# A change to a kernel

A Trainium2 kernel in raw Bass. Each change is traced through the code before it is run; then its result is given, and at the end why.

## The inputs

From the reference program:

~~~python
D_MODEL = 1024
BATCH = 1
SEQ = 512
DEPTH = 2
GRID_W = 64
CTX_LEN = 256
N_Q_HEADS = 8
N_KV_HEADS = 2
Q_PER_KV = N_Q_HEADS // N_KV_HEADS
HEAD_DIM = 64
WINDOW = 128
ATTN_BLOCK = WINDOW
ROPE_THETA = 10000.0
FNET_GROUPS = 4
FNET_GROUP_DIM = 128
ATTN_WIDTH = N_Q_HEADS * HEAD_DIM
KV_WIDTH = N_KV_HEADS * HEAD_DIM
FNET_WIDTH = FNET_GROUPS * FNET_GROUP_DIM
AB_IN_WIDTH = ATTN_WIDTH + 2 * KV_WIDTH + FNET_WIDTH
AB_OUT_WIDTH = ATTN_WIDTH + FNET_WIDTH
SGU_GROUPS = 8
SGU_GROUP_DIM = 128
SGU_WIDTH = SGU_GROUPS * SGU_GROUP_DIM
SGU_CHUNK = 128
PEER_HEADS = 8
PEER_NKEYS = 128
PEER_TOPK = 16
PEER_KEY_DIM = 256
PEER_EXPERTS = PEER_NKEYS * PEER_NKEYS
PEER_BLOCK = 128
N_MOD = 6
N_EVEN = (DEPTH + 1) // 2
N_ODD = DEPTH // 2
RMS_EPS = 1e-6
NEG_INF = -1e30
kernel_name = "hybrid_dit_swa_fnet_sgu_peer"
_drawn_inputs = setup_inputs
def setup_inputs(seed: int = 0) -> dict:
    key = jax.random.key(seed)
    ks = jax.random.split(key, 21)
    D = D_MODEL
    def nrm(k, shape, s):
        return jax.random.normal(k, shape, jnp.float32) * s
    return {
        "x": nrm(ks[0], (BATCH, SEQ, D), 1.0),
        "c": nrm(ks[1], (BATCH, D), 1.0),
        "ctx": nrm(ks[2], (BATCH, CTX_LEN, D), 1.0),
        "c_ctx": nrm(ks[3], (D,), 1.0),
        "ada_w": nrm(ks[4], (DEPTH, D, N_MOD * D), 0.3 * D ** -0.5),
        "ada_b": nrm(ks[5], (DEPTH, N_MOD * D), 0.02),
        "norm_mix_w": 1.0 + nrm(ks[6], (DEPTH, D), 0.02),
        "norm_ffn_w": 1.0 + nrm(ks[7], (DEPTH, D), 0.02),
        "ab_w_in": nrm(ks[8], (N_EVEN, D, AB_IN_WIDTH), D ** -0.5),
        "ab_w_out": nrm(ks[9], (N_EVEN, AB_OUT_WIDTH, D), AB_OUT_WIDTH ** -0.5),
        "attn_sink": nrm(ks[10], (N_EVEN, N_Q_HEADS), 0.5),
        "gs_w_in": nrm(ks[11], (N_ODD, D, 2 * SGU_WIDTH), D ** -0.5),
        "gs_norm_w": 1.0 + nrm(ks[12], (N_ODD, SGU_WIDTH), 0.02),
        "gs_w_s": nrm(ks[13], (N_ODD, SGU_GROUPS, SGU_CHUNK, SGU_CHUNK), SGU_CHUNK ** -0.5),
        "gs_b_s": 1.0 + nrm(ks[14], (N_ODD, SGU_GROUPS, SGU_CHUNK), 0.1),
        "gs_w_out": nrm(ks[15], (N_ODD, SGU_WIDTH, D), SGU_WIDTH ** -0.5),
        "peer_w_q": nrm(ks[16], (DEPTH, D, PEER_HEADS * PEER_KEY_DIM), D ** -0.5),
        "peer_keys": nrm(ks[17], (DEPTH, PEER_HEADS, 2, PEER_NKEYS, PEER_KEY_DIM // 2), (PEER_KEY_DIM // 2) ** -0.5),
        "peer_u": nrm(ks[18], (DEPTH, PEER_EXPERTS, D), D ** -0.5),
        "peer_v": nrm(ks[19], (DEPTH, PEER_EXPERTS, D), 1.0),
        "norm_out_w": 1.0 + nrm(ks[20], (D,), 0.02),
    }
def setup_inputs(seed=0):
    import zlib
    import numpy as np
    out = dict(_drawn_inputs(seed))
    spreads = {}
    factors = {'ctx': 3.51,
     'c_ctx': 2.764,
     'norm_mix_w': 5.601,
     'attn_sink': 8.0,
     'gs_norm_w': 8.0,
     'gs_b_s': 3.606,
     'norm_out_w': 2.95}
    for name, (base, spread) in spreads.items():
        noise = np.random.default_rng([zlib.crc32(name.encode()), seed]).standard_normal(out[name].shape)
        drawn = base * np.exp(spread * noise) if base else spread * noise
        out[name] = __import__('jax').numpy.asarray(drawn.astype(out[name].dtype))
    for name, factor in factors.items():
        out[name] = (out[name] * factor).astype(out[name].dtype)
    return out
~~~

## The kernel

This version passes the check below. Parts that the changes do not touch are left out, as marked.

~~~python
from contextlib import ExitStack
import numpy as np
import concourse.bass as bass
from concourse import mybir
F32 = mybir.dt.float32
F32R = mybir.dt.float32r
BF16 = mybir.dt.bfloat16
U32 = mybir.dt.uint32
ALU = mybir.AluOpType
ACT = mybir.ActivationFunctionType
AX = mybir.AxisListType
P = 128
D = 1024
KD = D // P
SEQ = 512
# ... lines 16 to 19 left out
N_MOD = 6
# ... lines 21 to 25 left out
FG = 4
SGU_G = 8
PH, NKEYS, TOPK = 8, 128, 16
HS = 2 * PH
HK = PH * TOPK
TG = 8
FETCHED = 2
LATER = 3
PICKED = FETCHED * P
# ... lines 35 to 41 left out
SMALL_ROWS = 64
ADA_ROWS = N_MOD * KD
class Lay:
    def __init__(self, nc, tag, at, size):
        self.nc, self.tag, self.at, self.end = nc, tag, at, at + size
    def sb(self, name, shape, dt=F32):
        size = mybir.dt.size(dt)
        for n in shape[1:]:
            size *= n
        got = self.nc.alloc_sbuf_tensor_at(f"{self.tag}_{name}", shape, dt, offset=self.at)
        self.at += -(-size // 32) * 32
        assert self.at <= self.end, (name, self.at, self.end)
        return got
class Room:
    def __init__(self, nc, tag):
        self.nc, self.tag, self.stack, self.sems = nc, tag, ExitStack(), []
# ... lines 58 to 66 left out
    def sb(self, name, shape, dt=F32):
        return self.stack.enter_context(self.nc.sbuf_tensor(f"{self.tag}_{name}", shape, dt))
    def ps(self, name, shape, dt=F32):
        return self.stack.enter_context(self.nc.psum_tensor(f"{self.tag}_{name}", shape, dt))
    def sem(self, name):
        self.sems.append(self.nc.alloc_semaphore(f"{self.tag}_{name}"))
# ... lines 73 to 83 stand in the diff
    nc.tensor.matmul(out, w_hi, x_hi, start=first, stop=False)
    nc.tensor.matmul(out, w_hi, x_lo, start=False, stop=False)
    return nc.tensor.matmul(out, w_lo, x_hi, start=False, stop=last)
class Modulations:
# ... lines 88 to 91 left out
    def __init__(self, nc, room, t, ada):
        self.nc, self.tiles, self.ada = nc, t["ada_tiles"], ada
        self.cond = room.sb("cond", [P, KD, self.COL])
        self.pick = room.sb("pick", [P, 2])
        self.bias = room.sb("bias", [P, DEPTH * ADA_ROWS])
        self.raw = [room.sb(f"raw{j}", [P, KD, D]) for j in range(2)]
        self.flat = room.sb("flat", [P, D])
        self.bank = room.ps("bank", [P, 512])
        self.s_in = [room.sem(f"vector_in{j}") for j in range(2)]
        self.s_mm, self.s_flat, self.s_taken = (room.sem(n) for n in ("vector_mm", "vector_flat", "vector_taken"))
    def load(self, sp, v):
        for j in range(0, KD, 2):
            sp.dma_start(self.raw[v % 2][:, j:j + 2, :], self.tiles[v][:, j:j + 2, :]).then_inc(self.s_in[v % 2], 16)
# ... lines 105 to 117 left out
    def multiply(self, pe, step):
        v, part = self.FIRST + step // self.STEPS, step % self.STEPS
        if part == 0:
            pe.wait_ge(self.s_in[v % 2], 64 * (v // 2 + 1))
# ... lines 122 to 129 left out
    def keep(self, act, step):
        v, part = self.FIRST + step // self.STEPS, step % self.STEPS
        if part < 2:
            act.wait_ge(self.s_mm, self.STEPS * v + part + 1)
            act.activation(self.flat[:, part * 512:(part + 1) * 512], self.bank[:, :], ACT.Copy).then_inc(self.s_flat, 1)
# ... lines 135 to 138 left out
    def take_vector(self, dve, v):
        dve.wait_ge(self.s_mm, self.STEPS * v + 3)
        at = slice(v * KD, (v + 1) * KD)
# ... lines 142 to 145 left out
def front_phase(nc, t, xT, small, ident, ones, eps, iota, hi, lo, ring, mods, kvcT, mixT, mod,
                split_at, mix_at):
    TILES, ROPED, KV = 6 + FG, 5, 4
    with Room(nc, "front") as r:
# ... lines 150 to 163 left out
        w_hi = [r.sb(f"w_hi{j}", [P, KD, P], F32R) for j in range(2)]
        w_lo = [r.sb(f"w_lo{j}", [P, KD, P], F32R) for j in range(2)]
# ... lines 166 to 172 left out
        s_rows, s_x, s_ctx, s_turn, s_col, s_clear, s_cond, s_pick = (
            r.sem(n) for n in ("rows", "x_in", "ctx_in", "turn", "col", "clear", "cond", "pick"))
        s_tables, s_set = r.sem("tables"), r.sem("set")
        s_square, s_pair, s_sum, s_std, s_rstd, s_gain, s_low = (
            r.sem(x) for x in ("square", "pair", "sum", "std", "rstd", "gain", "low"))
        s_x_scaled, s_x_moved, s_c_scaled, s_c_moved, s_c_low = (
            r.sem(x) for x in ("x_scaled", "x_moved", "c_scaled", "c_moved", "c_low"))
        s_w = [r.sem(f"w_in{j}") for j in range(2)]
        s_hi, s_lo, s_mm, s_out, s_kv, s_kept = (
            r.sem(x) for x in ("w_hi", "w_lo", "multiplied", "taken", "kv", "kv_taken"))
        s_swap, s_sin, s_cos, s_add = (r.sem(x) for x in ("swapped", "sin", "cos", "added"))
        block = r.block()
        @block.sync
        def _(sp):
            sp.dma_start(rows_a[:, :], t["small_rows"]).then_inc(s_rows, 16)
            sp.dma_start(rows_b[:, :], t["ada_b_rows"]).then_inc(s_rows, 16)
            sp.dma_start(ident[:, :], t["identity"]).then_inc(s_rows, 16)
            sp.dma_start(xT[:, :, :], t["xT"]).then_inc(s_x, 16)
            mods.load(sp, 0)
            sp.dma_start(ctxT[:, :, :], t["ctxT"]).then_inc(s_ctx, 16)
            mods.load(sp, 1)
            for j in range(2):
                sp.dma_start(ring[j][:, :, :], t["w_in"][j]).then_inc(s_w[j], 16)
            for to, source in ((swap[:, :], t["swap"]), (cos[:, :], t["rope_cos"]), (sin[:, :], t["rope_sin"]),
                               (iota[:, :, :], t["iota_b"])):
                sp.dma_start(to, source).then_inc(s_tables, 16)
            sp.wait_ge(mods.s_mm, 2)
            mods.load(sp, 2)
            for m in range(2, TILES):
                sp.wait_ge(s_lo, m - 1)
                sp.dma_start(ring[m % 2][:, :, :], t["w_in"][m]).then_inc(s_w[m % 2], 16)
                if m == 3:
                    sp.wait_ge(mods.s_mm, mods.STEPS + 2)
                    mods.load(sp, 3)
            sp.wait_ge(s_tables, 64)
        @block.gpsimd
        def _(pool):
            for k in range(KD):
                pool.wait_ge(s_x_moved, k + 1)
                nc.gpsimd.tensor_tensor(lo[:, k, :], modded[k % S][:, :], f32(hi[:, k, :]),
                                        ALU.subtract).then_inc(s_low, 1)
        @block.tensor
        def _(pe):
            pe.wait_ge(s_rows, 48)
            nc.tensor.transpose(turned[:, 0:SMALL_ROWS], rows_a[:, :], ident[0:SMALL_ROWS, 0:SMALL_ROWS])
            nc.tensor.transpose(turned[:, P:P + 96], rows_b[:, :], ident[0:96, 0:96]).then_inc(s_turn, 1)
# ... lines 219 to 221 left out
            def total(square, ps, n, first):
                for i in range(KD // 2):
                    pe.wait_ge(s_pair, first + i + 1)
# ... lines 225 to 227 left out
            def vector(v):
                pe.wait_ge(mods.s_in[v], 64)
# ... lines 230 to 240 left out
            def swapped(m):
# ... lines 242 to 246 left out
                nc.tensor.matmul(bank[m % 2][:, :], swap[:, :], mixT[:, m, :], start=True, stop=True).then_inc(s_swap, 1)
            for m in range(TILES):
                pe.wait_ge(s_lo, m + 1)
# ... lines 250 to 267 left out
        def _(act):
            act.wait_ge(s_col, 2)
            act.wait_ge(s_clear, 1)
            act.activation(mods.cond[:, :, 0], small[:, ROW_C:ROW_C + KD], ACT.Silu).then_inc(s_cond, 1)
            act.activation(mods.cond[:, :, 1], small[:, ROW_CCTX:ROW_CCTX + KD], ACT.Silu).then_inc(s_cond, 1)
            def flatten(v):
                if v >= 1:
                    act.wait_ge(mods.s_mm, mods.STEPS * v)
                for h in range(2):
                    act.wait_ge(mods.s_mm, mods.STEPS * v + h + 1)
                    act.activation(mods.flat[:, h * 512:(h + 1) * 512], bank[2 * v + h][:, :],
                                   ACT.Copy).then_inc(mods.s_flat, 1)
            def split_hi(m):
                act.wait_ge(s_w[m % 2], 16 * (m // 2 + 1))
                if m >= 2:
                    act.wait_ge(s_mm, m - 1)
                act.activation(w_hi[m % 2][:, :, :], ring[m % 2][:, :, :], ACT.Copy).then_inc(s_hi, 1)
            def take(m):
                act.wait_ge(s_kv if KV <= m < KV + 2 else s_mm, m - KV + 1 if KV <= m < KV + 2 else m + 1)
                act.activation(mixT[:, m, :], out[m % 2][:, :], ACT.Copy).then_inc(s_out, 1)
# ... lines 288 to 295 left out
            act.activation(x_rstd[:, :], out[0][:, :], ACT.Sqrt, bias=eps[:, 0:1], scale=1.0 / D).then_inc(s_std, 1)
# ... lines 297 to 301 left out
            act.activation(c_rstd[:, :], out[1][:, 0:CTX], ACT.Sqrt, bias=eps[:, 0:1], scale=1.0 / D).then_inc(s_std, 1)
# ... lines 303 to 312 left out
            for m in range(TILES):
# ... lines 314 to 319 left out
                if KV <= m < KV + 2:
                    act.wait_ge(s_mm, m + 1)
                    act.activation(kvcT[:, m - KV, :], kv[m - KV], ACT.Copy).then_inc(s_kept, 1)
        @block.vector
        def _(dve):
            nc.vector.memset(mods.cond[:, :, :], 0.0).then_inc(s_clear, 1)
            nc.vector.memset(ones[:, :], 1.0).then_inc(s_set, 1)
            nc.vector.memset(eps[:, :], EPS).then_inc(s_set, 1)
            dve.wait_ge(s_turn, 1)
            nc.vector.tensor_copy(small[:, :], turned[:, 0:SMALL_ROWS]).then_inc(s_col, 1)
# ... lines 330 to 402 left out
def final_phase(nc, src, weight, ones, eps, plain, out):
    with Room(nc, "nout") as r:
# ... lines 405 to 409 left out
        block = r.block()
        @block.sync
        def _(sp):
            for k in range(0, KD, 2):
                sp.wait_ge(s_n, k + 2)
                sp.dma_start(out[:, k:k + 2, :], plain[:, k:k + 2, :]).then_inc(s_out, 16)
            sp.wait_ge(s_out, 16 * KD // 2)
        @block.tensor
        def _(pe):
            for i in range(KD // 2):
                pe.wait_ge(s_pair, i + 1)
                mm = nc.tensor.matmul(total[:, :], ones[:, :], square[:, 2 * i, :],
                                      start=(i == 0), stop=(i == KD // 2 - 1))
            mm.then_inc(s_sum, 1)
        @block.scalar
        def _(act):
            for k in range(KD):
                act.activation(square[:, k, :], src[:, k, :], ACT.Square).then_inc(s_sq, 1)
            act.wait_ge(s_sum, 1)
            act.activation(rstd[:, :], total[:, :], ACT.Sqrt, bias=eps[:, 0:1], scale=1.0 / D).then_inc(s_std, 1)
        @block.vector
        def _(dve):
            for i in range(KD // 2):
                dve.wait_ge(s_sq, 2 * i + 2)
                nc.vector.tensor_tensor(square[:, 2 * i, :], square[:, 2 * i, :], square[:, 2 * i + 1, :],
                                        ALU.add).then_inc(s_pair, 1)
            dve.wait_ge(s_std, 1)
            nc.vector.reciprocal(rstd[:, :], rstd[:, :]).then_inc(s_rstd, 1)
            dve.wait_ge(s_rstd, 1)
            for k in range(KD):
                nc.vector.scalar_tensor_tensor(out=plain[:, k, :], in0=src[:, k, :], scalar=weight[:, k:k + 1],
                                               in1=rstd[:, :], op0=ALU.mult, op1=ALU.mult).then_inc(s_n, 1)
def entry_phase(nc, tag, ring, w, tiles, src, weight, shift, scale, hi, lo, ones, eps, take_act):
    with Room(nc, tag) as r:
# ... lines 444 to 449 left out
        w_hi = [r.sb(f"w_hi{j}", [P, KD, P], F32R) for j in range(2)]
        w_lo = [r.sb(f"w_lo{j}", [P, KD, P], F32R) for j in range(2)]
        out = [r.ps(f"out{j}", [P, 512]) for j in range(2)]
        total = r.ps("total", [P, 512])
        s_in = [r.sem(f"in{j}") for j in range(2)]
        s_square, s_pair, s_sum, s_std, s_rstd, s_gain, s_scaled, s_moved, s_low = (
            r.sem(x) for x in ("square", "pair", "sum", "std", "rstd", "gain", "scaled", "moved", "low"))
        s_hi, s_lo, s_mm, s_out = (r.sem(x) for x in ("hi", "lo", "multiplied", "taken"))
        block = r.block()
        @block.sync
        def _(sp):
            for j in range(2):
                sp.dma_start(ring[j][:, :, :], w[j]).then_inc(s_in[j], 16)
            with sp.Fori(1, tiles // 2) as it:
                for j in range(2):
                    sp.wait_ge(s_lo, it * 2 + j - 1)
                    sp.dma_start(ring[j][:, :, :], w[bass.ds(it * 2 + j, 1)].rearrange("o p k n -> (o p) k n")
                                 ).then_inc(s_in[j], 16)
        @block.gpsimd
        def _(pool):
            for k in range(KD):
                pool.wait_ge(s_moved, k + 1)
                nc.gpsimd.tensor_tensor(lo[:, k, :], modded[k % S][:, :], f32(hi[:, k, :]),
                                        ALU.subtract).then_inc(s_low, 1)
        @block.tensor
        def _(pe):
            for i in range(KD // 2):
                pe.wait_ge(s_pair, i + 1)
                mm = nc.tensor.matmul(total[:, :], ones[:, :], square[:, 2 * i, :], start=(i == 0),
                                      stop=(i == KD // 2 - 1))
            mm.then_inc(s_sum, 1)
            pe.sem_inc(s_mm, 2)
            for j in range(2):
                pe.wait_ge(s_lo, j + 1)
                for k in range(KD):
                    if j == 0:
                        pe.wait_ge(s_low, k + 1)
                    mm = three_passes(nc, out[j][:, :], w_hi[j][:, k, :], w_lo[j][:, k, :], hi[:, k, :], lo[:, k, :],
                                      k == 0, k == KD - 1)
                mm.then_inc(s_mm, 1)
            with pe.Fori(1, tiles // 2) as it:
                for j in range(2):
                    pe.wait_ge(s_lo, it * 2 + j + 1)
                    pe.wait_ge(s_out, it * 2 + j - 1)
                    for k in range(KD):
                        mm = three_passes(nc, out[j][:, :], w_hi[j][:, k, :], w_lo[j][:, k, :], hi[:, k, :], lo[:, k, :],
                                          k == 0, k == KD - 1)
                    mm.then_inc(s_mm, 1)
        @block.scalar
        def _(act):
            def split_hi(q, j):
                act.wait_ge(s_in[j], q * 16 + 16)
                act.wait_ge(s_mm, q * 2 + j + 1)
                act.activation(w_hi[j][:, :, :], ring[j][:, :, :], ACT.Copy).then_inc(s_hi, 1)
# ... lines 504 to 510 left out
            act.activation(rstd[:, :], total[:, :], ACT.Sqrt, bias=eps[:, 0:1], scale=1.0 / D).then_inc(s_std, 1)
# ... lines 512 to 526 left out
        def _(dve):
            def split_lo(q, j):
                dve.wait_ge(s_hi, q * 2 + j + 1)
                nc.vector.tensor_tensor(w_lo[j][:, :, :], ring[j][:, :, :], f32(w_hi[j][:, :, :]),
                                        ALU.subtract).then_inc(s_lo, 1)
# ... lines 532 to 552 left out
def attention_phase(nc, t, qkT, kcT, vT, vcT, ident, hi, lo, tables, mods):
    with Room(nc, "attn") as r:
# ... lines 555 to 566 left out
        q = {x: r.sem(x) for x in names}
        block = r.block()
# ... lines 569 to 574 left out
        def _(sp):
            sp.dma_start(mask[:, :, :], t["band_mask"]).then_inc(q["in"], 16)
            sp.dma_start(sink[:, :], t["attn_sink"].partition_broadcast(P)).then_inc(q["in"], 16)
            chan, seq_c, seq_s = tables
            sp.dma_start(chan[:, :], t["dft_chan"]).then_inc(q["dft"], 16)
            sp.dma_start(seq_c[:, :, :], t["dft_cos"]).then_inc(q["dft"], 16)
            sp.dma_start(seq_s[:, :, :], t["dft_msin"]).then_inc(q["dft"], 16)
            for v in range(mods.FIRST + 2, mods.COUNT):
                sp.wait_ge(mods.s_mm, mods.STEPS * (v - 2) + 2)
                mods.load(sp, v)
            sp.wait_ge(q["dft"], 48)
        @block.tensor
        def _(pe):
# ... lines 588 to 591 left out
            def scores(pair):
# ... lines 593 to 596 left out
                first, width = spans(n)[0][0], len(spans(n)) * P
# ... lines 598 to 648 left out
        def high_half(act, n):
            act.wait_ge(q["pv"], n + 1)
            act.activation(hi[:, 0:Q_PER_KV, n * P:(n + 1) * P],
                           ps_o[:, :].rearrange("p (j n) -> p j n", n=P), ACT.Copy).then_inc(q["ohi"], 1)
        @block.scalar
        def _(act):
            def context(u):
# ... lines 656 to 659 left out
                act.activation(s_sb[u % 2][:, c:c + CTX], ps_s[u % 2][:, 1, 0:CTX], ACT.Copy).then_inc(q["ctx"], 1)
# ... lines 661 to 685 left out
        def _(dve):
# ... lines 687 to 691 left out
            def low_half(n):
                dve.wait_ge(q["ohi"], n + 1)
                nc.vector.tensor_tensor(lo[:, 0:Q_PER_KV, n * P:(n + 1) * P],
                                        ps_o[:, :].rearrange("p (j n) -> p j n", n=P),
                                        f32(hi[:, 0:Q_PER_KV, n * P:(n + 1) * P]), ALU.subtract).then_inc(q["olo"], 1)
            def front(u):
# ... lines 698 to 714 left out
                dve.sem_inc(q["sc"], 1)
# ... lines 716 to 735 left out
            for u in range(len(units)):
                if u + 1 < len(units):
                    front(u + 1)
                back(u)
                if u >= PER_N and u % PER_N == 2:
                    low_half(u // PER_N - 1)
# ... lines 742 to 758 stand in the diff
                if g >= 2:
                    pe.wait_ge(s_mid, g - 1)
                for b in range(NB):
                    mm = nc.tensor.matmul(ps_a[g % 2][:, b // 2, (b % 2) * 256:(b % 2 + 1) * 256],
                                          fT[:, g, b * P:(b + 1) * P], chan[:, :], start=True, stop=True)
                mm.then_inc(s_a, 1)
            first(0)
            for g in range(FG):
                if g + 1 < FG:
                    first(g + 1)
                pe.wait_ge(s_mid, g + 1)
                if g >= 2:
                    pe.wait_ge(s_lo, g - 1)
                for b in range(NB):
                    nc.tensor.matmul(ps_y[g % 2][:, :], mid[g % 2][:, b, 0:P], seq_c[:, b, :], start=(b == 0), stop=False)
                    mm = nc.tensor.matmul(ps_y[g % 2][:, :], mid[g % 2][:, b, P:2 * P], seq_s[:, b, :],
                                          start=False, stop=(b == NB - 1))
# ... lines 776 to 781 stand in the diff
        @block.vector
        def _(dve):
            def low(g):
                dve.wait_ge(s_hi, g + 1)
                nc.vector.tensor_tensor(lo[:, 4 + g, :], ps_y[g % 2][:, :], f32(hi[:, 4 + g, :]),
                                        ALU.subtract).then_inc(s_lo, 1)
            for g in range(FG):
                dve.wait_ge(s_a, g + 1)
                if g >= 2:
                    dve.wait_ge(s_y, g - 1)
                nc.vector.tensor_copy(mid[g % 2][:, :, :],
                                      ps_a[g % 2][:, :, :].rearrange("p a (b n) -> p (a b) n", n=256)).then_inc(s_mid, 1)
# ... lines 794 to 800 stand in the diff
        v = [r.sb(f"v{b}", [P, D]) for b in range(NB)]
        square = r.sb("square", [P, D])
        stat = r.sb("stat", [P, NB, 4])
        gated = [r.sb(f"gated{j}", [P, NB, P]) for j in range(2)]
        prod = [r.sb(f"prod{j}", [P, SEQ]) for j in range(2)]
        ps_t = [r.ps(f"ps_t{j}", [P, 2, 512]) for j in range(2)]
# ... lines 807 to 818 stand in the diff
                if b >= 2:
                    pe.wait_ge(q["v"], b - 1)
                for m in range(KD):
                    mm = nc.tensor.transpose(ps_t[b % 2][:, m // 4, (m % 4) * P:(m % 4 + 1) * P],
                                             zT[:, KD + m, b * P:(b + 1) * P], ident[:, :])
                mm.then_inc(q["t"], 1)
            pe.wait_ge(q["vn"], NB)
            pe.wait_ge(q["in"], 32)
            for g in range(SGU_G):
                if g >= 2:
                    pe.wait_ge(q["sv"], g - 1)
                for b in range(NB):
                    mm = nc.tensor.matmul(ps_m[g % 2][:, b, :], v[b][:, g * P:(g + 1) * P], ws[:, g, :],
                                          start=True, stop=True)
                mm.then_inc(q["m"], 1)
        @block.scalar
        def _(act):
            for b in range(NB):
                act.wait_ge(q["v"], b + 1)
                if b >= 1:
                    act.wait_ge(q["sq"], b)
                act.activation(square[:, :], v[b][:, :], ACT.Square, accum_out=stat[:, b, 0:1]).then_inc(q["sq"], 1)
                act.wait_ge(q["sq"], b + 1)
                act.activation(stat[:, b, 1:2], stat[:, b, 0:1], ACT.Sqrt, bias=eps[:, 0:1],
                               scale=1.0 / D).then_inc(q["std"], 1)
# ... lines 844 to 849 stand in the diff
                dve.wait_ge(q["std"], b + 1)
                nc.vector.reciprocal(stat[:, b, 2:3], stat[:, b, 1:2]).then_inc(q["rs"], 1)
                dve.wait_ge(q["rs"], b + 1)
# ... lines 853 to 860 left out
            def low(g):
                dve.wait_ge(q["hi"], g + 1)
                nc.vector.tensor_tensor(lo[:, g, :], prod[g % 2][:, :], f32(hi[:, g, :]), ALU.subtract).then_inc(q["lo"], 1)
            for g in range(SGU_G):
                dve.wait_ge(q["m"], g + 1)
                if g >= 2:
                    dve.wait_ge(q["pr"], g - 1)
                nc.vector.scalar_tensor_tensor(
                    out=gated[g % 2][:, :, :], in0=ps_m[g % 2][:, :, :],
                    scalar=small[:, ROW_SGU + g:ROW_SGU + g + 1],
# ... lines 871 to 873 left out
                if g >= 2:
                    dve.wait_ge(q["lo"], g - 1)
                nc.vector.tensor_tensor(prod[g % 2][:, :], gated[g % 2][:, :, :].rearrange("p b n -> p (b n)"),
                                        zT[:, g, :], ALU.mult).then_inc(q["pr"], 1)
                if g >= 1:
                    low(g - 1)
            low(SGU_G - 1)
class Rows:
    def __init__(self, slots, spans):
        self.of, self.turn, self.before = [], [], []
        used, last = [0] * len(spans), [-1] * len(spans)
        for n in range(slots):
            j = min((j for j, (since, until) in enumerate(spans) if since <= n < until), key=lambda j: (last[j], j))
            self.of.append(j)
            self.turn.append(used[j])
            self.before.append(last[j])
# ... lines 890 to 896 stand in the diff
        self.eidx = room.sb("eidx", [P, FETCHED, HK], U32)
# ... lines 898 to 913 stand in the diff
        self.later_scores = later.sb("scores", [P, HS, NKEYS])
        norms = Lay(nc, f"norm{l}", at + half, 54 * P * 4)
        self.square = norms.sb("square", [P, KD, SEQ])
        self.rstd = norms.sb("rstd", [P, SEQ])
        self.gain = norms.sb("gain", [P, KD])
        self.scaled = [norms.sb(f"scaled{j}", [P, 2, PICKED]) for j in range(4)]
        self.first_late = 82
        begin = half + self.first_late * P * 4
        tops = Lay(nc, f"top{l}", at + begin, 2 * half - begin)
        self.val = tops.sb("val", [P, NB, HS, TOPK])
# ... lines 924 to 936 left out
        spare = Lay(nc, f"spare{l}", split_at, 2 * KD * SEQ * 4)
# ... lines 938 to 943 left out
        self.ring = spare.sb("ring", [P, KD, P])
# ... lines 945 to 947 left out
def peer_phase(nc, t, l, out_w, out_gate, xT, x_dram, hi, lo, ring, both, norm, ident, iota, one, gate, q):
    with Room(nc, f"exp{l}") as r:
        hs, hd = both[:, 0, :, :], both[:, 1, :, :]
        ones, eps, norm_weight, shift_pair, norm_scale = norm
        norm_shift = shift_pair[:, 0, :]
        DB = NB - FETCHED
        GROUPS = P // TG
# ... lines 955 to 991 left out
        asked = [ring[0], ring[1], q.third]
        raw = [ring[0], ring[1], q.ring]
        ITEMS = KD + HS
        AHEAD = 2
        SPLIT = [i for i in range(ITEMS) if not KD <= i < KD + AHEAD]
        NTH = {i: n + 1 for n, i in enumerate(SPLIT)}
        R = len(raw)
# ... lines 999 to 1021 left out
        later = [dn[:, 4 + 2 * j, 0:NKEYS] for j in range(2)]
        turned = [outs[:, :, :].rearrange("p j n -> p (j n)"), dn[:, 4:8, :].rearrange("p m n -> p (m n)")]
        scores = [ps_t[:, j, 0:LATER * NKEYS].rearrange("p (b n) -> p b n", n=NKEYS) for j in range(2)]
        moved = [dn[:, 5 + 2 * j, 0:2] for j in range(AHEAD)]
        total = ps_t[:, 1, :]
        s_taken, s_weighed, s_ahead, s_raised = (r.sem(x) for x in ("taken", "weighed", "asked_ahead", "raised"))
        s_square, s_pair, s_sum, s_std, s_rstd, s_gain, s_scaled, s_moved, s_low, s_later_score = (
            r.sem(x) for x in ("square", "pair", "sum", "std", "rstd", "gain", "scaled", "moved", "low", "later_scored"))
        s_w = [r.sem(f"w_in{j}") for j in range(len(asked))]
        s_keys, s_spill, s_rows, s_hi, s_lo, s_asked, s_q, s_score, s_held, s_top, s_later = (
            r.sem(x) for x in ("keys_in", "spilled", "turned_rows", "hi", "lo", "asked", "query", "scored", "later_held",
                               "top", "later_top"))
        s_in = [r.sem(f"in{j}") for j in range(R)]
        s_row = [r.sem(f"row_in{j}") for j in range(len(rows))]
        s_back = r.sem("stream_back")
        s_mm, s_act, s_halves, s_gev, s_turn, s_accT = (
            r.sem(x) for x in ("multiplied", "activated", "half_groups_multiplied", "gates_taken", "turned", "sums_turned"))
        s_routed, s_own = r.sem("routed"), r.sem("own_rows")
        s_share = r.sem("shares_known")
        s_d, s_less, s_exp, s_pack, s_apart, s_hot, s_eidx, s_used, s_gelu, s_wt, s_spread, s_post, s_res = (
            r.sem(x) for x in ("chain", "less", "exp", "packed", "apart", "hot", "experts_known", "row_used",
                               "dots_activated", "row_weights", "gates_spread", "acts_spread", "residual_added"))
        block = r.block()
# ... lines 1045 to 1050 stand in the diff
            sp.dma_start(q.keys[:, :, :], t["keysT"][l]).then_inc(s_keys, 16)
            sp.dma_start(q.iota_ak[:, :, :], t["iota_ak"]).then_inc(s_spill, 16)
            for i in range(3, ITEMS):
                if i - 3 in NTH:
                    sp.wait_ge(s_lo, NTH[i - 3])
                else:
                    sp.wait_ge(s_asked, i - 2)
                sp.dma_start(asked[i % 3][:, :, :], w[i]).then_inc(s_w[i % 3], 16)
# ... lines 1059 to 1062 left out
            for c in range(2 * NKEYS):
                if c < 2:
                    sp.wait_ge(s_lo, NTH[ITEMS - 3 + c])
# ... lines 1066 to 1069 left out
                if c < NKEYS:
                    sp.dma_start(raw[c % R][:, :, :], t["uT"][l][c]).then_inc(s_in[c % R], 16)
                else:
                    sp.dma_start(raw[c % R][:, :, :].rearrange("p k n -> p (k n)"),
                                 v_dram[l * NKEYS + c - NKEYS]).then_inc(s_in[c % R], 16)
        @block.gpsimd
        def _(pool):
            def split_lo(m):
                pool.wait_ge(s_hi, NTH[m])
                nc.gpsimd.tensor_tensor(q.w_lo[m % 3][:, :, :], asked[m % 3][:, :, :], f32(q.w_hi[m % 3][:, :, :]),
                                        ALU.subtract).then_inc(s_lo, 1)
# ... lines 1081 to 1107 left out
            def low(k):
                pool.wait_ge(s_moved, k + 1)
                nc.gpsimd.tensor_tensor(lo[:, k, :].rearrange("p (b n) -> p b n", b=2), both[:, :, k, :],
                                        f32(hi[:, k, :]).rearrange("p (b n) -> p b n", b=2),
                                        ALU.subtract).then_inc(s_low, 1)
            pool.wait_ge(s_lo, 2)
# ... lines 1114 to 1127 left out
        def _(pe):
            def project(i):
                pe.wait_ge(s_lo, i + 1)
# ... lines 1131 to 1160 left out
            def ask(m):
                i = KD + m
                pe.wait_ge(s_lo, NTH[i])
# ... lines 1164 to 1213 left out
            def up(c):
                pe.wait_ge(s_in[c % R], 16 * (c // R + 1))
# ... lines 1216 to 1236 left out
            def down(c):
                at = NKEYS + c
                pe.wait_ge(s_in[at % R], 16 * (at // R + 1))
# ... lines 1240 to 1253 left out
            for c in range(NKEYS):
                down(c)
            pe.wait_ge(s_act, NKEYS)
            for b in range(FETCHED):
                pe.wait_ge(s_used, HALF + (b + 1) * HK)
                to = (outs if b == 0 else ps_t)[:, :, :].rearrange("p j n -> p (j n)")
                for m in range(KD):
                    mm = nc.tensor.transpose(to[:, m * P:(m + 1) * P], acc[:, b, m * P:(m + 1) * P], ident[:, :])
                mm.then_inc(s_accT, 1)
        @block.scalar
        def _(act):
            def split_hi(m):
                act.wait_ge(s_w[m % 3], 16 * (m // 3 + 1))
                if m >= 3:
                    act.wait_ge(s_asked, m - 2)
                act.activation(q.w_hi[m % 3][:, :, :], asked[m % 3][:, :, :], ACT.Copy).then_inc(s_hi, 1)
# ... lines 1270 to 1277 stand in the diff
                act.wait_ge(s_taken, i + 1)
                act.activation(q.square[:, i, :], xT[:, i, :], ACT.Square).then_inc(s_square, 1)
            act.wait_ge(s_sum, 1)
            act.activation(q.rstd[:, :], total, ACT.Sqrt, bias=eps[:, 0:1], scale=1.0 / D).then_inc(s_std, 1)
            split_hi(KD + AHEAD)
            for k in range(KD):
                act.wait_ge(s_scaled, k + 1)
                act.activation(both[:, :, k, :], q.scaled[k % 4][:, :, :], ACT.Identity, bias=norm_shift[:, k:k + 1])
                act.activation(hi[:, k, :].rearrange("p (b n) -> p b n", b=2), q.scaled[k % 4][:, :, :], ACT.Identity,
                               bias=norm_shift[:, k:k + 1]).then_inc(s_moved, 1)
            split_hi(KD + AHEAD + 1)
            split_hi(KD + AHEAD + 2)
            for m in range(AHEAD, HS):
# ... lines 1291 to 1294 left out
                act.activation(q.qT[m % 3][:, :], query[m % 2], ACT.Copy).then_inc(s_q, 1)
# ... lines 1296 to 1333 left out
            def one_hots(g, half):
                b, h, heavy = g // GROUPS, 2 * g + half, q.heavy[half]
                first = g % GROUPS * TG + half * TG // 2
# ... lines 1337 to 1340 left out
                for side in range(2):
                    for k in range(TG // 2):
                        act.activation(heavy[:, side, k, :], iota[:, :, 0], ACT.Abs, scale=2.0,
                                       bias=q.index[:, b, side, first + k:first + k + 1]).then_inc(s_apart, 1)
# ... lines 1345 to 1352 left out
            def take_gates(g):
# ... lines 1354 to 1357 left out
                if c < NKEYS:
                    act.activation(gates[:, b, c:NKEYS, k * TG:(k + 1) * TG],
                                   ps_g[g % 2][:, :, c:NKEYS].rearrange("p k n -> p n k"), ACT.Copy).then_inc(s_gev, 1)
                else:
                    act.sem_inc(s_gev, 1)
# ... lines 1363 to 1379 left out
            act.wait_ge(s_mm, NKEYS)
            act.wait_ge(s_post, len(POST))
            act.dma_start(q.back[:, :, :], x_dram[:, :, PICKED:SEQ]).then_inc(s_back, 16)
            act.dma_start(hd[:, :, :], x_dram[:, :, 0:PICKED]).then_inc(s_back, 16)
            act.wait_ge(s_back, 32)
        @block.vector
        def _(dve):
# ... lines 1387 to 1397 left out
            low, high = slice(0, 8), slice(8, 16)
# ... lines 1399 to 1418 left out
            def later_top16(m):
# ... lines 1420 to 1434 left out
                if m == HS - 1:
                    settled()
                    dve.sem_inc(s_later, 1)
            def route(b, step, heads=(0, PH)):
# ... lines 1439 to 1444 left out
                first, second = val[:, hs_of, 0, :], val[:, hs_of, 1, :]
# ... lines 1446 to 1493 left out
                elif step < 22:
                    side, part = (step - 10) // 6, (step - 10) % 6
                    if part == 0:
                        at = q.place[:, side, ks].rearrange("p (h k) -> p h k", k=TOPK)
# ... lines 1498 to 1535 left out
            def columns(b):
                dve.wait_ge(s_turn, b - FETCHED + 1)
                at = ps_t[:, 0, 0:2 * P].rearrange("p (c n) -> p c n", n=P)
# ... lines 1539 to 1583 left out
            def weigh(m):
# ... lines 1585 to 1588 left out
                nc.vector.tensor_tensor(q.weighed[m][:, :, :], asked[i % 3][:, :, :],
                                        q.gain[:, :].unsqueeze(2).broadcast_to([P, KD, P]), ALU.mult).then_inc(s_weighed, 1)
            def raise_ahead(m):
                dve.wait_ge(s_asked, KD + m + 1)
                nc.vector.tensor_copy(q.moved[:, m, :], moved[m])
                nc.vector.tensor_tensor(q.qT[m][:, :], query[m % 2], q.rstd[:, :], ALU.mult).then_inc(s_raised, 1)
                dve.wait_ge(s_raised, m + 1)
                nc.vector.tensor_scalar(q.qT[m][:, :], q.qT[m][:, :], q.moved[:, m, 0:1], None, ALU.add).then_inc(s_ahead, 1)
# ... lines 1597 to 1606 stand in the diff
                                               in1=xT[:, i, :], op0=ALU.mult, op1=ALU.add).then_inc(s_taken, 1)
                if i in (2, 4, 6):
                    j = i // 2 - 1
# ... lines 1610 to 1628 left out
            for m in range(HS):
# ... lines 1630 to 1639 left out
            for i in range(SHIFT, SLOTS):
# ... lines 1641 to 1649 left out
                if i == max(COLUMNS_AT):
                    settled()
                    dve.sem_inc(s_routed, 1)
# ... lines 1653 to 1658 left out
            dve.wait_ge(s_mm, 2 * NKEYS)
# ... lines 1660 to 1663 left out
            for b in range(FETCHED):
                dve.wait_ge(s_accT, b + 1)
                sums = (outs if b == 0 else ps_t)[:, :, :].rearrange("p j n -> p (j n)")
                at = slice(b * P, (b + 1) * P)
                for m in range(KD):
                    nc.vector.scalar_tensor_tensor(out=xT[:, m, at], in0=sums[:, m * P:(m + 1) * P],
                                                   scalar=gate[:, m:m + 1], in1=hd[:, m, at],
                                                   op0=ALU.mult, op1=ALU.add).then_inc(s_res, 1)
def program(nc, t, out):
    x_dram = nc.dram_tensor("stream", (P, KD, SEQ), F32, kind="Internal").ap()
    with Room(nc, "all") as r:
        xT = r.sb("xT", [P, KD, SEQ])
        split_at = -(-nc.sbuf_base // 32) * 32
        hi = r.sb("h_hi", [P, KD, SEQ], F32R)
        lo = r.sb("h_lo", [P, KD, SEQ], F32R)
        small = r.sb("small", [P, SMALL_ROWS])
        ada = r.sb("ada", [P, 2, DEPTH * ADA_ROWS])
        ident = r.sb("ident", [P, P])
        ones = r.sb("ones", [P, P])
        eps = r.sb("eps", [P, 1])
        iota_b = r.sb("iota_b", [P, NKEYS, 2], BF16)
        ring = [r.sb(f"ring{j}", [P, KD, P]) for j in range(2)]
        def mod(l, which, cond=0):
            at = (l * N_MOD + which) * KD
            return ada[:, cond, at:at + KD]
# ... lines 1689 to 1694 stand in the diff
            mix_at = -(-nc.sbuf_base // 32) * 32
            mixT = m0.sb("mixT", [P, 6 + FG, SEQ])
            front_phase(nc, t, xT, small, ident, ones, eps, iota_b, hi, lo, ring, mods, kvcT, mixT, mod,
# ... lines 1698 to 1717 stand in the diff
            y = fr.sb("y", [P, KD, SEQ])
            final_phase(nc, xT, small[:, ROW_OUT:ROW_OUT + KD], ones, eps, y, out)
def tiles_of(w):
# ... lines 1721 to 1724 left out
def constants():
# ... lines 1726 to 1731 left out
    for p in range(P):
        d = p % HEAD_DIM
        ang = (row if d < half else col)[:, d % (half // 2)]
        low = d % half < half // 2
        cos[p] = np.cos(ang)
        sin[p] = -np.sin(ang) if low else np.sin(ang)
        swap[p + (half // 2 if low else -(half // 2)), p] = 1
# ... lines 1739 to 1791 left out
~~~

## The check

Each version is built for the chip and then run in the instruction-level simulator with its race detector on. The run must end, and the outputs must be finite and agree with the reference within bounds. A version can fail by a data race, a semaphore race, a deadlock, NaN or inf, wrong values, a read of memory that it has not written, or a refusal by the build. The simulator fills memory that was never written with NaN and refuses most reads of bytes that still belong to an earlier tile.

## Change 1, to the kernel above

~~~diff
--- before.py
+++ after.py
@@ -73,11 +73,26 @@
         return self.sems[-1]
     def block(self):
         return self.stack.enter_context(self.nc.Block())
-def preload(r, sp, ring, w):
-    s = r.sem("ahead")
-    for j in range(2):
-        sp.dma_start(ring[j][:, :, :], w[j]).then_inc(s, 16)
-    sp.wait_ge(s, 32)
+class Ahead:
+    SIZE = 4 * KD * P * 4
+    def __init__(self, nc, tag, at, room):
+        lay = Lay(nc, f"ahead_{tag}", at, self.SIZE)
+        self.nc = nc
+        self.hi = [lay.sb(f"hi{j}", [P, KD, P], F32R) for j in range(2)]
+        self.lo = [lay.sb(f"lo{j}", [P, KD, P], F32R) for j in range(2)]
+        self.s_in, self.s_hi, self.s_lo = (room.sem(x) for x in ("ahead_in", "ahead_hi", "ahead_lo"))
+    def load(self, sp, ring, w):
+        for j in range(2):
+            sp.dma_start(ring[j][:, :, :], w[j]).then_inc(self.s_in, 16)
+    def high(self, act, ring):
+        act.wait_ge(self.s_in, 32)
+        for j in range(2):
+            act.activation(self.hi[j][:, :, :], ring[j][:, :, :], ACT.Copy).then_inc(self.s_hi, 1)
+    def low(self, pool, ring):
+        for j in range(2):
+            pool.wait_ge(self.s_hi, j + 1)
+            self.nc.gpsimd.tensor_tensor(self.lo[j][:, :, :], ring[j][:, :, :], f32(self.hi[j][:, :, :]),
+                                         ALU.subtract).then_inc(self.s_lo, 1)
 def f32(ap):
     return ap.bitcast(F32)
 def three_passes(nc, out, w_hi, w_lo, x_hi, x_lo, first, last):
@@ -742,17 +757,21 @@
                 if 2 <= u <= len(steps) + 1:
                     mods.take(dve, u - 2)
             low_half(NB - 1)
-def fourier_phase(nc, t, fT, tables, hi, lo, ring):
+def fourier_phase(nc, t, fT, tables, hi, lo, ring, first_at):
     with Room(nc, "fft") as r:
         chan, seq_c, seq_s = tables
         mid = [r.sb(f"mid{j}", [P, NB, 2 * P]) for j in range(2)]
         ps_a = [r.ps(f"ps_a{j}", [P, 2, 512]) for j in range(2)]
         ps_y = [r.ps(f"ps_y{j}", [P, 512]) for j in range(2)]
         s_a, s_mid, s_y, s_hi, s_lo = (r.sem(x) for x in ("a", "mid", "y", "hi", "lo"))
+        first = Ahead(nc, "about", first_at, r)
         block = r.block()
         @block.sync
         def _(sp):
-            preload(r, sp, ring, t["w_ab_out"])
+            first.load(sp, ring, t["w_ab_out"])
+        @block.gpsimd
+        def _(pool):
+            first.low(pool, ring)
         @block.tensor
         def _(pe):
             def first(g):
@@ -776,6 +795,7 @@
                 mm.then_inc(s_y, 1)
         @block.scalar
         def _(act):
+            first.high(act, ring)
             for g in range(FG):
                 act.wait_ge(s_y, g + 1)
                 act.activation(hi[:, 4 + g, :], ps_y[g % 2][:, :], ACT.Copy).then_inc(s_hi, 1)
@@ -794,7 +814,7 @@
                 if g >= 1:
                     low(g - 1)
             low(FG - 1)
-def sgu_phase(nc, t, zT, small, ident, eps, hi, lo, ring):
+def sgu_phase(nc, t, zT, small, ident, eps, hi, lo, ring, first_at):
     with Room(nc, "sgu") as r:
         ws = r.sb("ws", [P, SGU_G, P])
         bs = r.sb("bs", [P, SGU_G * P])
@@ -807,12 +827,16 @@
         ps_m = [r.ps(f"ps_m{j}", [P, NB, P]) for j in range(2)]
         names = ("in", "t", "v", "sq", "std", "rs", "vn", "m", "sv", "pr", "hi", "lo")
         q = {x: r.sem(x) for x in names}
+        first = Ahead(nc, "gsout", first_at, r)
         block = r.block()
         @block.sync
         def _(sp):
             sp.dma_start(ws[:, :, :], t["sgu_wT"]).then_inc(q["in"], 16)
             sp.dma_start(bs[:, :], t["gs_b_s"].partition_broadcast(P)).then_inc(q["in"], 16)
-            preload(r, sp, ring, t["w_gs_out"])
+            first.load(sp, ring, t["w_gs_out"])
+        @block.gpsimd
+        def _(pool):
+            first.low(pool, ring)
         @block.tensor
         def _(pe):
             for b in range(NB):
@@ -844,6 +868,8 @@
             for g in range(SGU_G):
                 act.wait_ge(q["pr"], g + 1)
                 act.activation(hi[:, g, :], prod[g % 2][:, :], ACT.Copy).then_inc(q["hi"], 1)
+                if g == 1:
+                    first.high(act, ring)
         @block.vector
         def _(dve):
             def scale_rows(b):
@@ -890,7 +916,7 @@
             used[j], last[j] = used[j] + 1, n
         self.last = last
 class Experts:
-    def __init__(self, nc, room, l, split_at):
+    def __init__(self, nc, room, l, split_at, first_at):
         half = NKEYS * P * 4
         at = -(-nc.sbuf_base // 32) * 32
         self.gates = room.sb("gates", [P, 2, NKEYS, P])
@@ -898,16 +924,20 @@
         self.prob = room.sb("prob", [P, FETCHED, HK])
         self.dots = room.sb("dots", [P, FETCHED, HK])
         asks = Lay(nc, f"ask{l}", at, half)
-        self.w_hi = [asks.sb(f"w_hi{j}", [P, KD, P], F32R) for j in range(3)]
-        self.w_lo = [asks.sb(f"w_lo{j}", [P, KD, P], F32R) for j in range(3)]
         self.third = asks.sb("third", [P, KD, P])
         self.qT = [asks.sb(f"qT{j}", [P, SEQ]) for j in range(3)]
-        self.keys = asks.sb("keys", [P, HS, NKEYS])
         self.kept = asks.sb("kept", [P, LATER, NKEYS])
         self.idx = asks.sb("idx", [P, LATER, TOPK], U32)
         self.first_pick = asks.sb("first_pick", [P, PH // 2, TOPK, TOPK], BF16)
+        self.moved = asks.sb("moved", [P, 2, 2])
+        assert asks.at <= first_at
+        asks.at = first_at
+        self.w_hi = [asks.sb(f"w_hi{j}", [P, KD, P], F32R) for j in range(2)]
+        self.w_lo = [asks.sb(f"w_lo{j}", [P, KD, P], F32R) for j in range(2)]
+        self.w_hi.append(asks.sb("w_hi2", [P, KD, P], F32R))
+        self.w_lo.append(asks.sb("w_lo2", [P, KD, P], F32R))
+        self.keys = asks.sb("keys", [P, HS, NKEYS])
         self.weighed = [asks.sb(f"weighed{j}", [P, KD, P]) for j in range(2)]
-        self.moved = asks.sb("moved", [P, 2, 2])
         later = Lay(nc, f"later{l}", at + half + 64 * P * 4, 18 * P * 4)
         self.later_kept = later.sb("kept", [P, NKEYS])
         self.later_idx = later.sb("idx", [P, TOPK], U32)
@@ -1045,6 +1075,7 @@
         @block.sync
         def _(sp):
             w = [out_w[i] for i in range(KD)] + [t["w_peer_q"][l][m] for m in range(HS)]
+            sp.sem_inc(s_lo, 2)
             for i in range(2):
                 sp.sem_inc(s_w[i], 16)
             sp.dma_start(asked[2][:, :, :], w[2]).then_inc(s_w[2], 16)
@@ -1270,8 +1301,8 @@
             def hold(m):
                 act.wait_ge(s_later_score, m + 1)
                 act.activation(q.later_scores[:, m, :], later[m % 2], ACT.Copy).then_inc(s_held, 1)
-            for i in range(3):
-                split_hi(i)
+            act.sem_inc(s_hi, 2)
+            split_hi(2)
             for i in range(KD):
                 if i + 3 < KD:
                     split_hi(i + 3)
@@ -1597,10 +1628,6 @@
             nc.vector.tensor_scalar(q.gain[:, :], norm_scale, 1.0, None, ALU.add).then_inc(s_gain, 1)
             dve.wait_ge(s_gain, 1)
             nc.vector.tensor_tensor(q.gain[:, :], q.gain[:, :], norm_weight, ALU.mult).then_inc(s_gain, 1)
-            for i in range(2):
-                dve.wait_ge(s_hi, i + 1)
-                nc.vector.tensor_tensor(q.w_lo[i][:, :, :], asked[i][:, :, :], f32(q.w_hi[i][:, :, :]),
-                                        ALU.subtract).then_inc(s_lo, 1)
             for i in range(KD):
                 dve.wait_ge(s_asked, i + 1)
                 nc.vector.scalar_tensor_tensor(out=xT[:, i, :], in0=query[i % 2], scalar=out_gate[:, i:i + 1],
@@ -1689,6 +1716,7 @@
         def shifts(l):
             at = (l * N_MOD + SH_F) * KD
             return ada[:, :, at:at + KD]
+        first_at = -(-nc.sbuf_base // 32) * 32 + 2 * KD * PICKED * 4 + Ahead.SIZE
         with Room(nc, "mix0") as m0:
             kvcT = m0.sb("kvcT", [P, 2, CTX])
             mods = Modulations(nc, m0, t, ada)
@@ -1698,20 +1726,22 @@
                         split_at, mix_at)
             tables = (m0.sb("chan", [P, 2 * P]), m0.sb("seq_c", [P, NB, SEQ]), m0.sb("seq_s", [P, NB, SEQ]))
             attention_phase(nc, t, mixT, kvcT[:, 0, :], mixT[:, 5, :], kvcT[:, 1, :], ident, hi, lo, tables, mods)
-            fourier_phase(nc, t, mixT[:, 6:6 + FG, :], tables, hi, lo, ring)
+            fourier_phase(nc, t, mixT[:, 6:6 + FG, :], tables, hi, lo, ring, first_at)
         for l in range(DEPTH):
             if l == 1:
                 with Room(nc, "mix1") as m1:
                     zT = m1.sb("zT", [P, 2 * KD, SEQ])
+                    assert -(-nc.sbuf_base // 32) * 32 == first_at
+                    m1.sb("first", [P, Ahead.SIZE // 4])
                     entry_phase(nc, "gsin", ring, t["w_gs_in"], 2 * KD, xT, small[:, ROW_MIX + KD:ROW_MIX + 2 * KD],
                                 mod(1, SH_M), mod(1, SC_M), hi, lo, ones, eps,
                                 take_act=lambda k, ps: nc.scalar.activation(
                                     zT[:, bass.ds(k, 1), :].rearrange("p o n -> p (o n)"), ps, ACT.Gelu_apprx_tanh))
-                    sgu_phase(nc, t, zT, small, ident, eps, hi, lo, ring)
+                    sgu_phase(nc, t, zT, small, ident, eps, hi, lo, ring, first_at)
             ffn_w = small[:, ROW_FFN + l * KD:ROW_FFN + (l + 1) * KD]
             with Room(nc, f"peer{l}") as pr:
                 both = pr.sb("both", [P, 2, KD, PICKED])
-                q = Experts(nc, pr, l, split_at)
+                q = Experts(nc, pr, l, split_at, first_at)
                 peer_phase(nc, t, l, t["w_gs_out" if l else "w_ab_out"], mod(l, G_M), xT, x_dram, hi, lo, ring, both,
                            (ones, eps, ffn_w, shifts(l), mod(l, SC_F)), ident, iota_b, ones, mod(l, G_F), q)
         with Room(nc, "final") as fr:
~~~

### Trace

1. The diff, hunk by hunk.
- `preload` goes. `Ahead` arrives: four 4096-byte F32R tiles placed by `Lay`, semaphores `ahead_in/hi/lo`, and methods on SP, ACT and Pool.
- `fourier_phase` and `sgu_phase`: `first_at`, an `Ahead`, a Pool block, and a `high` call on ACT (at the start, or after `g == 1`).
- `Experts`: the `ask` tiles are reordered so that `w_hi[0:2]` and `w_lo[0:2]` sit at `first_at`.
- `peer_phase`: SP gains `sp.sem_inc(s_lo, 2)`. ACT gains `act.sem_inc(s_hi, 2)` and keeps only `split_hi(2)`. DVE loses the low splits of tiles 0 and 1.
- `program`: `first_at` is computed, `mix1` reserves `first`, and an assert is added.

2. Names. Does `def first(g)` in the Fourier PE function replace the `Ahead` object? That function is nested in `_(pe)`, so its `first` is local there. The SP, Pool and ACT functions close over the outer `first`, the `Ahead`. `f32` is defined below the class but is looked up only when called. In SGU there is no second `first`. Closed.

3. Addresses. Let B be the aligned base when `first_at` is computed. `2 * KD * PICKED * 4` = 16384 and `Ahead.SIZE` = 16384, so `first_at` = B+32768 and the tiles end at B+49152. Order in `Ahead`: hi0, hi1, lo0, lo1. `Experts` writes the same order after `asks.at = first_at`: two `w_hi`, then two `w_lo`. All four addresses match.

4. Does `asks` fit? `both` takes B to B+16384, so `at` = B+16384. Then third 4096, qT 6144, kept 1536, idx 192, first_pick 2048, moved 32: 14048 bytes, below the 16384 the assert allows. From `first_at`: 16384 for the four tiles, 8192 for the third pair, keys 8192, weighed 8192. Relative to `at` the end is 16384+40960 = 57344, below `half` = 65536. Fits, and the later tiles of the second half keep their places.

5. Are live bytes of `mix0` hit in the Fourier phase? kvcT takes 2048 and cond, pick and bias about 1400 bytes; raw0 and raw1 are 32768 each and follow. They reach past B+67000, so B+32768 to B+49152 falls inside raw0 and raw1. `mixT`, the tables and `mid` come later. Could a modulation still read raw? The loads end in attention with `for v in range(mods.FIRST + 2, mods.COUNT)`, and that phase runs `mods.take` in its own block. The Fourier phase does not receive `mods`. No live reader is printed.

6. `mix1`: zT is 16×512×4 = 32768 bytes, so the aligned base after it is B+32768 and the assert holds. `m1.sb("first", ...)` is 4096×4 = 16384 bytes, which keeps entry and SGU tiles off the range. SGU's own tiles come to about 37 KB above it; the top stays far below the peer room's, which has 131072 bytes of gates.

7. Semaphores in `Ahead`. SP issues two DMAs, each adding 16 to `s_in`; ACT waits for 32, the full sum, so an intermediate count shared by both transfers decides nothing. The Trainium skill's DMA page says only the full increment means all data landed. ACT writes hi0, then hi1, adding 1 each; Pool waits 1 then 2. Both increments come from one engine whose queue the skill calls strict FIFO. Pool reads `ring[j]` and hi[j], both in SBUF, and writes lo[j]; an equivalent subtraction with the same dtypes is legal in `split_lo`. No PSUM operand reaches Pool.

8. SP no longer waits for its loads. Can the ring be read or replaced before landing? ACT holds the wait for 32 inside the block, and the next block comes after this one. `s_lo` of `Ahead` has no waiter, but the producing Pool instruction belongs to the block. `Room`'s closing lines are left out; the ending they give is what separates every phase's reused tiles. Can ACT's wait stall the phase? In Fourier it needs only DMAs; in SGU it comes after `hi[:, 1, :]` is issued and also needs only DMAs. No cycle.

9. Peer counts. `NTH[0]`=1, `NTH[1]`=2, `NTH[2]`=3. s_lo goes to 2 from SP; Pool has `pool.wait_ge(s_lo, 2)` before its first splits in the printed order, so its increments begin at 3. PE `project(0)` waits 1, `project(1)` 2, `project(2)` 3, the last needing Pool. s_hi: ACT adds 2, then `split_hi(2)` gives 3, and Pool's `split_lo(2)` waits 3, which needs both. Can a wait for 3 be met by other increments? The count without tile 2 is only 2, and `split_hi(3)` follows it on ACT. Unambiguous.

10. Ring reuse. SP at i = 3 waits `s_lo` ≥ 1, already true, and overwrites `ring[0]`. The removed splits were its readers in this block; ACT and Pool read it in the previous phase. At i = 4, `ring[1]` is likewise free. At i = 5, `third` needs s_lo 3, Pool's read of tile 2. s_w[0] gets 16 by `sem_inc` and 16 by the DMA; `split_hi(3)` waits 32. Middle trip: m = 3 writes `w_hi[0]` after s_asked ≥ 1, so project 0 has read both halves; Pool's `w_lo[0]` follows via s_hi 4. At m = 7, slot 1, s_asked ≥ 5 covers project 4, its previous user. Closed.

11. First read of `w_hi[0]` in peer: its bytes were written under the `ahead_about` name, or `ahead_gsout` for l = 1, in F32R by ACT, and lo by Pool. Early peer writes include third (B+16384 up), the third pair `w_hi[2]` and `w_lo[2]` (from `first_at`+16384), keys (from `first_at`+24576) and weighed; none touches the four tiles. Bytes are written before the read.

12. Lifetimes of moved tiles against `gates[:, 0]`. A gate row is 512 bytes, so third through moved now occupy rows 0 to 27, where `w_hi` and `w_lo` once lay; kept, idx and first_pick formerly lay at rows 84 to 91. If gate rows were written in ascending order while top-16 work still used those tiles, the move would expose them. The lines that write early activations, and their waits, are left out. The printed `take_gates` writes `c:NKEYS`, whose c is not shown. No printed line shows a conflict; this place stays open.

13. Weighing. The names, bytes, counts and ring hand-over close. The riskiest new access is PE's first read of `q.w_lo[0]`, written a phase earlier by Pool; matching offsets from `first_at` and the phase boundary close it, though the boundary's lines are not shown. The only open doubt is the moved kept, idx and first_pick tiles under the gates. With no printed fault, the forecast is a pass, with that reservation.

Verdict before the run: it passes the check (chance of passing: 70 in 100).

### Result

The version read memory that it had not written, or went out of bounds.

~~~text
RuntimeError: Attempt to read data for sbuf tensor ask0_w_hi0_2687 (id: 85) accessed memory that's potentially conflicting with
  - ahead_about_hi0_2531 (line 51, 
~~~

## Trying a fix

The message, cut after "(line 51, ", refuses a read of `ask0_w_hi0_2687` (id 85): its bytes still belong to `ahead_about_hi0_2531`. In the Fourier phase `first.high` writes hi0 as a tile of `Ahead`. `Experts` then sets `asks.at = first_at` and makes a second tile, `w_hi0`, at that address. Since ACT now runs only `split_hi(2)` before projection 0, nothing writes `ask0_w_hi0` before PE reads it. Step 11 matched bytes, not tiles. A repair that keeps the splits early has to hand the written tiles themselves to the peer phase. hi1, lo0, lo1 and the four `ahead_gsout` tiles of layer 1 have the same slip. Returning `first` from both phases and putting its tiles into `q` mends all eight and keeps the splits early.

~~~diff
--- before.py
+++ after.py
@@ -815,4 +815,5 @@
                     low(g - 1)
             low(FG - 1)
+    return first
 def sgu_phase(nc, t, zT, small, ident, eps, hi, lo, ring, first_at):
     with Room(nc, "sgu") as r:
@@ -905,4 +906,5 @@
                     low(g - 1)
             low(SGU_G - 1)
+    return first
 class Rows:
     def __init__(self, slots, spans):
@@ -1727,5 +1729,5 @@
             tables = (m0.sb("chan", [P, 2 * P]), m0.sb("seq_c", [P, NB, SEQ]), m0.sb("seq_s", [P, NB, SEQ]))
             attention_phase(nc, t, mixT, kvcT[:, 0, :], mixT[:, 5, :], kvcT[:, 1, :], ident, hi, lo, tables, mods)
-            fourier_phase(nc, t, mixT[:, 6:6 + FG, :], tables, hi, lo, ring, first_at)
+            first = fourier_phase(nc, t, mixT[:, 6:6 + FG, :], tables, hi, lo, ring, first_at)
         for l in range(DEPTH):
             if l == 1:
@@ -1738,9 +1740,10 @@
                                 take_act=lambda k, ps: nc.scalar.activation(
                                     zT[:, bass.ds(k, 1), :].rearrange("p o n -> p (o n)"), ps, ACT.Gelu_apprx_tanh))
-                    sgu_phase(nc, t, zT, small, ident, eps, hi, lo, ring, first_at)
+                    first = sgu_phase(nc, t, zT, small, ident, eps, hi, lo, ring, first_at)
             ffn_w = small[:, ROW_FFN + l * KD:ROW_FFN + (l + 1) * KD]
             with Room(nc, f"peer{l}") as pr:
                 both = pr.sb("both", [P, 2, KD, PICKED])
                 q = Experts(nc, pr, l, split_at, first_at)
+                q.w_hi[0:2], q.w_lo[0:2] = first.hi, first.lo
                 peer_phase(nc, t, l, t["w_gs_out" if l else "w_ab_out"], mod(l, G_M), xT, x_dram, hi, lo, ring, both,
                            (ones, eps, ffn_w, shifts(l), mod(l, SC_F)), ident, iota_b, ones, mod(l, G_F), q)
~~~

Projections 0 and 1 now read the very tiles that ACT and Pool wrote, in both layers. `Experts` still reserves the same four addresses, so every total stays as before, and no semaphore count changes. The tiles come from `alloc_sbuf_tensor_at`, so they likely outlive the phase's room. What remains is a second fault hidden by the first, above all the moved `kept`, `idx` and `first_pick` under the gate rows; a pass is likelier. Chance of passing: 77 in 100.

The patched version passed the check.

The pass bears out the ownership fault. The message shows it for `ask0_w_hi0` alone; the same slip in the other seven tiles follows from the code. The program's work and order do not change: `q.w_hi[0:2], q.w_lo[0:2] = first.hi, first.lo` only renames bytes, so the patch quiets the check; it was not run on a chip. "before PE reads it" rests partly on left-out lines of `project`, since the message names no engine. The splits stay in the earlier phases; four unused `ask` tiles per layer remain in `Experts`.

## Why change 1 failed

The rule comes from the check's text: most reads of bytes that still belong to an earlier tile are refused. Before the change `split_hi(i)` for the first tiles, and the DVE subtraction into `q.w_lo[i]`, wrote the `ask` tiles themselves inside the peer block, ahead of the first projections. With the order that the end of each block gives, whose lines are left out, a chip would read the same F32R bytes at the same address, so only the checker objects.

The trace in hindsight. Step 11 went wrong. It noted that the bytes "were written under the `ahead_about` name" and still closed with "Bytes are written before the read", as if equal addresses and dtype sufficed.

Step 3's matching offsets are right but prove only where the bytes lie. Step 13 repeats the slip. It singles out the right kind of access, though as `q.w_lo[0]`, where the message reports the high half, and closes it by those offsets and the phase boundary. So the doubt it calls the only open one was not the only one.

Step 12's open doubt about `kept`, `idx` and `first_pick` was no fault in this check: the patched version keeps those tiles at the same places and passed. The counts in steps 4, 9 and 10 stand on a recount.

To carry over. When a change fills a buffer through one tensor and reads it through a second one placed at the same address, check that the reader uses the tensor that was last written there, or a view of it: under this checker, equal bytes and a sound order are not enough.
